# A change to a kernel

A Trainium2 kernel in raw Bass. Each change is traced through the code before it is run; then its result is given, and at the end why.

## The inputs

From the reference program:

~~~python
D_MODEL = 1024
BATCH = 1
SEQ = 1024
DEPTH = 2
N_ATTN_HEADS = 4
QK_NOPE_DIM = 128
QK_ROPE_DIM = 64
QK_HEAD_DIM = QK_NOPE_DIM + QK_ROPE_DIM
V_HEAD_DIM = 128
Q_RANK = 256
KV_RANK = 128
ATTN_WIDTH = N_ATTN_HEADS * V_HEAD_DIM
ROPE_THETA = 10000.0
Q_BLOCK = 128
CONV_CH = 512
CONV_WIDTH = 31
CONV_PAD = CONV_WIDTH // 2
D_MIX = ATTN_WIDTH + CONV_CH
IN_WIDTH = Q_RANK + KV_RANK + QK_ROPE_DIM + 2 * CONV_CH
N_EXPERTS = 16
CAPACITY_FACTOR = 2
EXPERT_FF = 1024
N_MOD = 6
EPS = 1e-6
DEPTH_2 = 1
HG_HEADS = 4
HG_KDIM = 128
HG_VDIM = 128
HG_WIDTH = HG_HEADS * HG_KDIM
CHUNK = 32
LRU_WIDTH = 512
LRU_BLOCKS = 8
LRU_BLOCK_DIM = LRU_WIDTH // LRU_BLOCKS
CONV_WIDTH_2 = 4
LRU_C = 8.0
D_MIX_2 = HG_WIDTH + LRU_WIDTH
D_IN = 4 * HG_WIDTH + 2 * LRU_WIDTH
D_FF = -(-8 * D_MODEL // (3 * 256)) * 256
_drawn_inputs = setup_inputs
def setup_inputs(seed=0):
    out = dict(first_inputs(seed))
    for name, value in second_inputs(seed + 1).items():
        if name != "x":
            out[name + "_2"] = value
    return out
def setup_inputs(seed=0):
    import zlib
    import numpy as np
    out = dict(_drawn_inputs(seed))
    spreads = {}
    factors = {'norm1_g': 4.03,
     'b_ada': 3.274,
     'q_latent_g': 8.0,
     'kv_latent_g': 4.405,
     'q_head_g': 8.0,
     'k_head_g': 8.0,
     'conv_b': 6.992,
     'conv_norm_g': 3.014,
     'conv_norm_b': 8.0,
     'norm2_g': 2.926,
     'mix_norm_w_2': 3.621,
     'hg_norm_w_2': 24.519,
     'lru_ba_2': 47.559,
     'lru_bx_2': 29.464,
     'ffn_norm_w_2': 13.245,
     'final_norm_w_2': 7.475,
     'conv_b_2': 4.688}
    for name, (base, spread) in spreads.items():
        noise = np.random.default_rng([zlib.crc32(name.encode()), seed]).standard_normal(out[name].shape)
        drawn = base * np.exp(spread * noise) if base else spread * noise
        out[name] = __import__('jax').numpy.asarray(drawn.astype(out[name].dtype))
    for name, factor in factors.items():
        out[name] = (out[name] * factor).astype(out[name].dtype)
    return out
~~~

## The kernel

This version passes the check below. Parts that the changes do not touch are left out, as marked.

~~~python
from contextlib import ExitStack, contextmanager
import numpy as np
import concourse.bass as bass
from concourse import mybir
F32 = mybir.dt.float32
F32R = mybir.dt.float32r
I32 = mybir.dt.int32
U32 = mybir.dt.uint32
ALU = mybir.AluOpType
ACT = mybir.ActivationFunctionType
AX = mybir.AxisListType
P = 128
S = 1024
D = 1024
DT = D // P
# ... lines 16 to 51 left out
HG = 4
# ... lines 53 to 87 left out
    def wait(self, n=None):
# ... lines 89 to 92 left out
def build(nc, A, stop=99, depth=DEPTH):
    sem_names = {}
    with ExitStack() as top:
        def sb(name, shape, dt=F32, ctx=top):
            return ctx.enter_context(nc.sbuf_tensor(name, shape, dt))
# ... lines 98 to 129 left out
        sq_sum = sb("sq_sum", [P, S])
# ... lines 131 to 141 left out
        def setup():
            with ExitStack() as ctx:
# ... lines 144 to 161 left out
                zeroed, sq_done, sq_added = sem("su_zeroed"), sem("su_sq_done"), sem("su_sq_added")
                mod_cols = psum[:, 7, 0:DEPTH * N_MOD * DT].rearrange("p (i b j) -> p i b j", b=ADA_BUFS, j=HALF // P)
                with nc.Block() as block:
# ... lines 165 to 185 left out
                    def _(pe):
                        pe.sem_inc(rows_turned, 1)
                        pe.sem_inc(w_used, 4)
# ... lines 189 to 211 left out
                    def _(act):
# ... lines 213 to 223 left out
                        for k in range(DT):
                            if k >= 2:
                                act.wait_ge(sq_added, max(1, k - 2))
                            act.activation(red[:, k % 2, :], x[:, k, :], ACT.Square).then_inc(sq_done, 1)
# ... lines 228 to 237 left out
                    def _(dve):
                        ch = Chain(dve, dve_step)
                        dve.sem_inc(w_lo, 2 * ADA_BUFS)
# ... lines 241 to 263 left out
                        for k in range(1, DT):
                            dve.wait_ge(sq_done, k + 1)
                            if k > 1:
                                dve.wait_ge(sq_added, k - 1)
                            dve.tensor_tensor(sq_sum[:], red[:, 0, :] if k == 1 else sq_sum[:], red[:, k % 2, :],
                                              ALU.add).then_inc(sq_added, 1)
# ... lines 270 to 283 left out
        def norm_tensors(tag, ctx, room=None):
# ... lines 285 to 297 left out
        def norm_pe(pe, t):
            token_sums(pe, psum[:, 0, 0:TB], sq_sum).then_inc(t["summed"], 1)
# ... lines 300 to 308 left out
        def split_tensors(tag, K, ctx):
# ... lines 310 to 312 left out
            for n in ("loaded", "split", "done", "read"):
# ... lines 314 to 320 left out
        def split_tile(eng, w, b, n):
# ... lines 322 to 324 left out
            eng.wait_ge(w["done"][b], used)
# ... lines 326 to 328 left out
        def split_tiles(pool, w, pairs):
            for b in range(2):
                pool.sem_inc(w["split"][b], 1)
# ... lines 332 to 340 left out
        def linear(pe, x_hi, x_lo, K, w, pairs, inputs, between=None):
            for b in range(2):
                pe.sem_inc(w["done"][b], 1)
            for part in range(2):
                if part and between is not None:
                    between()
                for b in range(2):
# ... lines 348 to 354 left out
                    if part:
                        mm.then_inc(w["done"][b], 1)
            with pe.Fori(1, pairs) as i:
                for b in range(2):
# ... lines 359 to 363 left out
                    mm.then_inc(w["done"][b], 1)
        def tile_of(t):
            return lambda n: t[bass.ds(n, 1)].rearrange("a p (k m) -> p (a k) m", m=P)
        def layer(l):
            with ExitStack() as ctx:
# ... lines 369 to 374 left out
                gate = (modl[:, 2, :], modl[:, 5, :])
                with ExitStack() as mixing:
# ... lines 377 to 395 left out
                    if stop > 3:
                        conv_norm_and_mix(l, lc, mix, gate[0])
                if stop > 4:
                    with own_semaphores():
                        experts_part(l, gain, shift[1], gate[1])
        def conv_taps(dve, lc, y, mix, step, done):
            at = [done]
            def more(n):
                for _ in range(n):
                    j, t = divmod(at[0], TAPS_PAD)
                    if t and at[0] > done:
                        dve.wait_ge(step, at[0] - done)
# ... lines 408 to 412 left out
        def project(l, lcols, modl, gain, lc, shift, lat, y, mix):
            with ExitStack() as ctx:
# ... lines 415 to 419 left out
                done, read = w["done"], w["read"]
# ... lines 421 to 423 left out
                with nc.Block() as block:
# ... lines 425 to 439 left out
                    def _(act):
                        act.sem_inc(read[0], 1)
# ... lines 442 to 450 left out
                        with act.Fori(0, CT) as j:
                            act.wait_ge(done[0], j + 2)
                            act.wait_ge(read[1], j + 1)
                            act.activation(sig, banks(0), ACT.Sigmoid).then_inc(read[0], 1)
                        with act.Fori(0, 2) as i:
                            for b in range(2):
                                act.wait_ge(done[b], i + CT + 2)
# ... lines 458 to 460 left out
                    def _(dve):
                        dve.sem_inc(read[1], 1)
# ... lines 463 to 483 left out
                        for j in range(CT):
                            dve.wait_ge(done[1], j + 2)
# ... lines 486 to 494 left out
        def heads(l, lc, lat, q, y, mix):
            q_nope, q_rope, k_nope, k_rope, v = q["q_nope"], q["q_rope"], q["k_nope"], q["k_rope"], q["v"]
            k_hi, k_lo, k_parts = q["k_hi"], q["k_lo"], q["k_parts"]
            with ExitStack() as ctx:
# ... lines 499 to 505 left out
                sq, rot = mix[:, 0:2, :], mix[:, 2, :]
# ... lines 507 to 510 left out
                names = ("w_in", "sq_done", "q_added", "lat_summed", "lat_root", "lat_rstd", "diag_done", "spread_done", "lat_done",
                         "summed", "prod", "raw_done", "v_prod", "v_copied", "row_root", "root_turned", "rstd", "q_scaled",
                         "turned", "sin_part", "cos_part", "roped", "k_done", "k_rounded", "k_split", "rope_split", "conv_step")
                (w_in, sq_done, q_added, lat_summed, lat_rooted, lat_inverted, diag_done, spread_done, lat_done,
# ... lines 515 to 526 left out
                with nc.Block() as block:
# ... lines 528 to 535 left out
                    def _(act):
                        for k in range(4):
# ... lines 538 to 541 left out
                            act.activation(sq[:, k % 2, :], lat[:, k, :], ACT.Square).then_inc(sq_done, 1)
# ... lines 543 to 545 left out
                        for n in range(len(tiles)):
# ... lines 547 to 549 left out
                            act.activation(sq[:, n % 2, :], banks(2 * (n % 2)), ACT.Square).then_inc(sq_done, 1)
# ... lines 551 to 577 left out
                    def _(dve):
# ... lines 579 to 581 left out
                        dve.wait_ge(sq_done, 2)
                        dve.tensor_tensor(sq[:, 0, :], sq[:, 0, :], sq[:, 1, :], ALU.add).then_inc(q_added, 1)
# ... lines 584 to 593 left out
                        dve.wait_ge(sq_done, 4)
# ... lines 595 to 604 left out
                        for n, (kind, j) in enumerate(tiles):
                            dve.wait_ge(sq_done, 5 + n)
# ... lines 607 to 636 left out
                    def _(pe):
                        def head_squares(n, k, first, last):
                            for half in range(2):
                                mm = pe.matmul(psum[0:2 * HEADS, 6 + half, :], sel[:, n, :], sq[:, k, half * HALF:(half + 1) * HALF],
# ... lines 641 to 652 left out
                        token_sums(pe, lat_sums[:, 0:TB], sq[:, 0, :]).then_inc(lat_summed, 1)
                        pe.wait_ge(sq_done, 3)
                        token_sums(pe, lat_sums[:, TB:2 * TB], sq[:, 0, :]).then_inc(lat_summed, 1)
                        pe.wait_ge(sq_done, 4)
# ... lines 657 to 664 left out
                        for n, (kind, j) in enumerate(tiles):
                            if n >= 2:
                                pe.wait_ge(sq_done, 3 + n)
# ... lines 668 to 677 left out
                            if n:
                                pe.wait_ge(sq_done, 4 + n)
                                head_squares(n - 1, (n - 1) % 2, False, False)
                        pe.wait_ge(sq_done, 4 + len(tiles))
# ... lines 682 to 702 left out
        def attend(lc, y, mix, q):
            q_nope, q_rope, v = q["q_nope"], q["q_rope"], q["v"]
            k_hi, k_lo, k_parts = q["k_hi"], q["k_lo"], q["k_parts"]
            with ExitStack() as ctx:
# ... lines 707 to 730 left out
                with nc.Block() as block:
# ... lines 732 to 773 left out
                    def _(pe):
# ... lines 775 to 783 left out
                        for b in range(2):
                            pe.sem_inc(pv_done[b], 1)
# ... lines 786 to 807 left out
                    def _(act):
                        def exps(h, slot, g, blk):
                            act.wait_ge(neg_done, g + 1)
                            act.activation(probs[:, slot, :], score_slot(slot), ACT.Exp, bias=neg_max[:, slot:slot + 1],
                                           scale=q["q_scale"][:, h, blk], accum_out=row_sum[:, slot:slot + 1]).then_inc(exp_done, 1)
                        for b in range(2):
                            act.sem_inc(copied[b], 1)
                            act.sem_inc(out_copied[b], 1)
                        exps(0, 0, 0, slice(0, 1))
                        exps(1, 1, 1, slice(0, 1))
                        with act.Fori(0, TB) as blk:
                            nxt = (blk + 1) % TB
                            for h in range(HEADS):
                                g = HEADS * blk + h
                                slot = h % 2
                                act.wait_ge(pv_done[slot], 2 * blk + h // 2 + 1)
                                for b in range(2):
                                    act.wait_ge(turned[b], g + 1)
                                    act.copy(probs_t[:, slot, b * (TB // 2):(b + 1) * (TB // 2), :],
                                             psum[:, 4 + b, :].rearrange("p (t m) -> p t m", m=P)).then_inc(copied[b], 1)
                                exps((h + 2) % HEADS, slot, g + 2, bass.ds(blk if h < 2 else nxt, 1))
                                act.wait_ge(pv_done[slot], 2 * blk + h // 2 + 2)
                                act.copy(mix[:, h, bass.ds(blk * P, P)], psum[:, 6 + slot, 0:P]).then_inc(out_copied[slot], 1)
                    @block.vector
                    def _(dve):
                        def maxima(h, slot, g, blk):
                            dve.wait_ge(scores_done, g + 1)
                            dve.reduce_max(row_max[:, slot:slot + 1], score_slot(slot), AX.X).then_inc(maxes, 1)
                            dve.wait_ge(maxes, g + 1)
                            dve.tensor_scalar(neg_max[:, slot:slot + 1], row_max[:, slot:slot + 1], q["q_neg"][:, h, blk], None,
                                              ALU.mult).then_inc(neg_done, 1)
                        def normalise(slot, g):
                            dve.wait_ge(exp_done, g + 1)
                            dve.reciprocal(inv_sum[:, slot:slot + 1], row_sum[:, slot:slot + 1]).then_inc(inv_done, 1)
                            dve.wait_ge(inv_done, g + 1)
                            dve.tensor_scalar(probs[:, slot, :], probs[:, slot, :], inv_sum[:, slot:slot + 1], None,
                                              ALU.mult).then_inc(probs_done, 1)
                        def conv_tap(blk, t):
                            if t:
                                dve.wait_ge(conv_step, n_conv * blk + t + 1)
                            tile, tap = (CT - 1, HEADS * blk + t) if t < HEADS else (CT - 2, blk + TAPS_PAD - TB)
                            acc = mix[:, HEADS + tile, :]
                            src = y[:, tile, bass.ds(tap, S)]
                            dve.scalar_tensor_tensor(out=acc, in0=src, scalar=taps[:, t:t + 1], in1=acc,
                                                     op0=ALU.mult, op1=ALU.add).then_inc(conv_step, 1)
                        dve.sem_inc(conv_step, 1)
                        maxima(0, 0, 0, slice(0, 1))
                        maxima(1, 1, 1, slice(0, 1))
                        normalise(0, 0)
                        with dve.Fori(0, TB) as blk:
                            nxt = (blk + 1) % TB
                            dve.wait_ge(taps_in, 2 * blk + 2)
                            dve.wait_ge(conv_step, n_conv * blk + 1)
                            for h in range(HEADS):
                                g = HEADS * blk + h
                                slot = h % 2
                                conv_tap(blk, h)
                                if h == HEADS - 1:
                                    conv_tap(blk, HEADS)
                                normalise(1 - slot, g + 1)
                                maxima((h + 2) % HEADS, slot, g + 2, bass.ds(blk if h < 2 else nxt, 1))
# ... lines 869 to 874 stand in the diff
                w = split_tensors("lo", DT, ctx)
                mix_hi, mix_lo = (sb(f"lo_mix_{n}", [P, DT, S], F32R, ctx) for n in ("hi", "lo"))
                names = ("means", "centred", "sq", "added", "var_sum", "root", "rstd", "diag", "spread", "scaled", "silu", "hi", "lo", "sq_done",
                         "sq_added")
                (means, centred, sq_done, added, var_sum, root, rstd, diag_done, spread_done, scaled, silu, hi_done,
                 lo_done, x_sq_done, x_sq_added) = [sem("cn_" + n) for n in names]
                rows = [mix[:, HEADS + j, :] for j in range(CT)]
                mean_banks, spread_banks, var_cols = banks(2), banks(6), psum[:, 2, 0:TB]
                tiles = tile_of(A["w_out"])
                with nc.Block() as block:
                    @block.sync
                    def _(sp):
# ... lines 887 to 893 stand in the diff
                        def variance():
                            pe.wait_ge(added, CT - 1)
                            token_sums(pe, var_cols, acc).then_inc(var_sum, 1)
                            spread(pe, spread_banks, diag, diag_done).then_inc(spread_done, 1)
                        for half in range(2):
                            for j in range(CT):
                                mm = pe.matmul(bank(2 + half), ones, rows[j][:, half * HALF:(half + 1) * HALF],
                                               start=j == 0, stop=j == CT - 1)
                        mm.then_inc(means, 1)
                        linear(pe, mix_hi, mix_lo, DT, w, DT // 2, lo_done, variance)
                    @block.vector
                    def _(dve):
                        def low_part(k):
                            dve.wait_ge(hi_done, k + 1)
                            dve.tensor_tensor(mix_lo[:, k, :], mix[:, k, :], mix_hi[:, k, :].bitcast(F32),
                                              ALU.subtract).then_inc(lo_done, 1)
                        def add(j):
                            dve.wait_ge(sq_done, j + 1)
                            if j > 1:
                                dve.wait_ge(added, j - 1)
                            dve.tensor_tensor(acc[:], sq[:, 0, :] if j == 1 else acc[:], sq[:, j % 2, :], ALU.add).then_inc(added, 1)
                        for b in range(2):
                            dve.sem_inc(w["read"][b], 1)
                        for k in range(HEADS):
                            low_part(k)
                        dve.wait_ge(means, 1)
                        for j in range(CT):
                            dve.scalar_tensor_tensor(out=rows[j], in0=mean_banks, scalar=-1.0 / CONV_CH, in1=rows[j],
                                                     op0=ALU.mult, op1=ALU.add).then_inc(centred, 1)
                            if j >= 2:
                                add(j - 1)
                        add(CT - 1)
                        dve.wait_ge(root, 1)
                        dve.reciprocal(stat[:, 1, :], stat[:, 0, :]).then_inc(rstd, 1)
                        dve.wait_ge(rstd, 1)
                        for b in range(TB):
                            dve.tensor_scalar(diag[:, b, :], ident, stat[:, 1, b:b + 1], None, ALU.mult).then_inc(diag_done, 1)
                        dve.wait_ge(spread_done, 1)
                        for j in range(CT):
                            dve.tensor_tensor(rows[j], rows[j], spread_banks, ALU.mult).then_inc(scaled, 1)
                            if j >= 2:
# ... lines 935 to 941 stand in the diff
                            act.copy(mix_hi[:, k, :], mix[:, k, :]).then_inc(hi_done, 1)
                        for j in range(CT):
                            act.wait_ge(centred, j + 1)
                            if j >= 2:
                                act.wait_ge(added, max(1, j - 2))
                            act.activation(sq[:, j % 2, :], rows[j], ACT.Square).then_inc(sq_done, 1)
                        act.wait_ge(var_sum, 1)
                        act.activation(stat[:, 0, :], var_cols, ACT.Sqrt, bias=EPS, scale=1.0 / CONV_CH).then_inc(root, 1)
                        for j in range(CT):
                            act.wait_ge(scaled, j + 1)
                            act.activation(rows[j], rows[j], ACT.Silu, scale=lc("conv_g")[:, j:j + 1],
# ... lines 953 to 959 stand in the diff
                mix_hi, mix_lo = (sb(f"{tag}_mix_{n}", [P, DT, S], F32R, ctx) for n in ("hi", "lo"))
                sq = sb(f"{tag}_sq", [P, 2, S], F32, ctx)
                hi_done, lo_done, x_back, sq_done, sq_added = [sem(f"{tag}_{n}") for n in (
                    "hi_done", "lo_done", "x_back", "sq_done", "sq_added")]
                with nc.Block() as block:
                    @block.sync
                    def _(sp):
                        for b in range(2):
                            sp.dma_start(w["raw"][b][:], tiles(b)).then_inc(w["loaded"][b], 16)
                        sp.wait_ge(lo_done, DT)
                        back(sp).then_inc(x_back, 16)
                        with sp.Fori(1, DT // 2) as i:
                            for b in range(2):
                                sp.wait_ge(w["split"][b], 2 * i + 1)
# ... lines 974 to 986 stand in the diff
                    @block.vector
                    def _(dve):
                        for b in range(2):
                            dve.sem_inc(w["read"][b], 1)
                        for k in range(DT):
                            dve.wait_ge(hi_done, k + 1)
                            dve.tensor_tensor(mix_lo[:, k, :], rows(k), mix_hi[:, k, :].bitcast(F32),
# ... lines 994 to 1006 stand in the diff
                    xn = x[:, bass.ds(2 * i + b, 1), :].rearrange("p a s -> p (a s)")
                    if gate is None:
                        ins = dve.tensor_tensor(xn, banks(4 * b), xn, ALU.add)
                    else:
# ... lines 1011 to 1020 stand in the diff
                slot_gate = sb("slot_gate", [P, EXPERTS], F32, ctx)
                with ExitStack() as running:
                    raw = [sb(f"ex_raw{i}", [P, 4, HALF], F32, running) for i in range(RAW)]
                    hi, lo = ([sb(f"ex_{n}{i}", [P, 4, HALF], F32R, running) for i in range(SPLIT_EARLY)] for n in ("hi", "lo"))
                    loaded = [sem(f"ex_loaded{i}") for i in range(RAW)]
                    w_hi, w_lo = sem("ex_w_hi"), sem("ex_w_lo")
                    pieces = (expert_pieces(l), raw, hi, lo, loaded, w_hi, w_lo)
                    route(l, gain, shift, slots, slot_gate, pieces)
                    if stop > 5:
                        run_experts(slots, slot_gate, pieces)
                if stop > 5:
                    combine(gate)
        def load_ahead(sp, e, j, pieces):
            load_piece, raw, _, _, loaded, _, w_lo = pieces
            split = sp.snap(sp.to_reg(PIECES * e + j + 1))
            sp.wait_ge(w_lo, 1)
            sp.wait_ge(w_lo, split)
            ahead = j + RAW
            load_piece(sp, raw[j % RAW], e + ahead // PIECES, ahead % PIECES).then_inc(loaded[j % RAW], 16)
        def route(l, gain, shift, slots, slot_gate, pieces):
            load_piece, raw, hi, lo, loaded, w_hi, w_lo = pieces
            with ExitStack() as ctx:
                h = sb("rt_h", [P, DT, S], F32, ctx)
                rows = sb("rt_rows", [P, 2, D], F32, ctx)
                t = norm_tensors("n2", ctx, rows[:, 0, :])
                w_r = sb("w_r", [P, DT, EXPERTS], F32, ctx)
                logit = sq_sum[0:EXPERTS, :]
                aff = sb("aff", [P, TB, EXPERTS], F32, ctx)
                stat = sb("rt_stat", [P, 3, TB], F32, ctx)
                assert CAP == P and S // 2 == HALF
                halves = sb("rt_halves", [P, TB // 2, 2, EXPERTS], F32, ctx)
                aff_t = sq_sum[0:2 * EXPERTS, 0:HALF]
                best = sb("best", [2 * EXPERTS, CAP], F32, ctx)
                place = sb("place", [2 * EXPERTS, CAP], U32, ctx)
                place_f = sb("place_f", [2 * EXPERTS, CAP], F32, ctx)
                chosen = sb("chosen", [P, 2, 2, EXPERTS], F32, ctx)
                pick = sb("rt_pick", [P, 3, EXPERTS], F32, ctx)
                part = sb("rt_part", [P, 2, DT, P], F32, ctx)
                names = ("w_in", "scaled", "h_ready", "logits", "logit_copied", "turned", "soft", "exp_done", "aff_done",
                         "aff_turned", "aff_copied", "step", "place_done", "back", "chosen", "flipped", "slots_done", "zeroed", "rows_out")
                (w_in, scaled, h_ready, logits, logit_copied, turned, soft, exp_done, aff_done, aff_turned, aff_copied, step,
                 place_done, back, chosen_done, flipped, slots_done, zeroed, rows_out) = [sem("rt_" + n) for n in names]
                part_in = [sem(f"rt_part_in{b}") for b in range(2)]
                row_turned = [sem(f"rt_row_turned{b}") for b in range(2)]
                row_copied = [sem(f"rt_row_copied{b}") for b in range(2)]
                flip_psum = psum[:, 4, 0:4 * EXPERTS].rearrange("p (a b e) -> p a b e", a=2, b=2)
                soft_psum = psum[:, 4, 0:TB * EXPERTS].rearrange("p (t e) -> p t e", e=EXPERTS)
                with nc.Block() as block:
                    @block.sync
                    def _(sp):
                        sp.dma_start(w_r[:], A["w_router"][bass.ds(l, 1)].rearrange("a (k p) e -> p (a k) e", p=P)).then_inc(w_in, 16)
                        sp.sem_inc(rows_out, 32)
                        with sp.Fori(0, TB) as i:
                            sp.dma_start(moe_rows[bass.ds(i * P, P), :], zero_row[:]).then_inc(zeroed, 16)
                        for j in range(RAW):
                            load_piece(sp, raw[j], 0, j).then_inc(loaded[j], 16)
                        for j in range(SPLIT_EARLY):
                            load_ahead(sp, 0, j, pieces)
# ... lines 1079 to 1095 left out
                    def _(act):
                        for b in range(2):
                            act.sem_inc(row_copied[b], 1)
# ... lines 1099 to 1156 left out
                    def _(pe):
                        for b in range(2):
                            pe.sem_inc(row_turned[b], 1)
# ... lines 1160 to 1202 left out
        def run_experts(slots, slot_gate, pieces):
            _, raw, hi, lo, loaded, w_hi, w_lo = pieces
            with ExitStack() as ctx:
# ... lines 1206 to 1226 left out
                with nc.Block() as block:
# ... lines 1228 to 1237 left out
                    def _(pool):
# ... lines 1239 to 1243 left out
                        def scatter(e, count, written, left):
# ... lines 1245 to 1251 left out
                            pool.sem_inc(ye_free, 1)
                        pool.sem_inc(ye_free, 1)
# ... lines 1254 to 1350 left out
                    def _(dve):
# ... lines 1352 to 1365 left out
                            dve.tensor_tensor(hid_lo[:, four(f), :], in_bank(hid_bank[f]), hid_hi[:, four(f), :].bitcast(F32),
                                              ALU.subtract).then_inc(hid_lo_done, 1)
                        def output(e):
                            dve.wait_ge(w_used, PIECES * e + PIECES)
                            dve.wait_ge(ye_free, e + 1)
                            for o in range(2):
                                dve.tensor_scalar(ye[:, o * HALF:(o + 1) * HALF], bank(6 + o), slot_gate[:, bass.ds(e, 1)], None,
                                                  ALU.mult).then_inc(ye_done, 1)
                        def expert(e, more):
                            for j in range(PARTS, PIECES + PARTS):
                                if j < PIECES or more:
                                    split_lo(e, j)
                                if j == 6:
                                    hidden(e, 0)
                                if j == 8:
                                    hidden_lo(e, 0)
                                if j == 10:
                                    hidden(e, 1)
                                    if more:
                                        rows_lo(e + 1)
                                if j == 12:
                                    hidden_lo(e, 1)
                                if j == 14:
                                    output(e)
                        dve.sem_inc(ye_done, 2)
                        rows_lo(0)
                        for j in range(SPLIT_EARLY, PARTS):
                            split_lo(0, j)
                        with dve.Fori(0, last) as e:
                            expert(e, True)
                        expert(last, False)
        def combine(gate):
            with ExitStack() as ctx:
                rows = [sb(f"cb_rows{b}", [P, TB, 2 * P], F32, ctx) for b in range(2)]
                loaded = [sem(f"cb_loaded{b}") for b in range(2)]
                turned = [sem(f"cb_turned{b}") for b in range(2)]
                read = [sem(f"cb_read{b}") for b in range(2)]
                sq = sb("cb_sq", [P, 2, S], F32, ctx)
                sq_done, sq_added = sem("cb_sq_done"), sem("cb_sq_added")
                with nc.Block() as block:
                    @block.sync
                    def _(sp):
                        for n in range(DT // 2):
                            if n >= 2:
                                sp.wait_ge(turned[1], n)
                            sp.dma_start(rows[n % 2][:], moe_rows[:, 2 * n * P:2 * (n + 1) * P].rearrange(
                                "(t p) m -> p t m", p=P)).then_inc(loaded[n % 2], 16)
                    @block.tensor
                    def _(pe):
                        for j in range(2):
                            pe.sem_inc(turned[j], 1)
                        with pe.Fori(0, DT // 4) as i:
                            for b in range(2):
                                pe.wait_ge(loaded[b], 16 * i + 16)
                                for j in range(2):
                                    pe.wait_ge(read[j], 2 * i + b + 1)
                                    for t in range(TB):
                                        mm = pe.transpose(banks(4 * j)[:, t * P:(t + 1) * P], rows[b][:, t, j * P:(j + 1) * P], ident)
# ... lines 1424 to 1433 stand in the diff
                            dve.sem_inc(read[b], 1)
                        add_to_x(dve, turned, read, gate, (sq, sq_done, sq_added))
        def second(out):
            def s2(name):
                return scols[:, SC[name][0]:SC[name][1]]
            with ExitStack() as ctx:
                mix = sb("mix2", [P, DT, S], F32, ctx)
                with ExitStack() as before:
                    qfg = sb("qfg", [P, 3, HG, S], F32, before)
                    last = sb("hg_last", [P, HG, NCH], F32, before)
                    lru, v, lru_x, kd = x[:, 0:LT, :], x[:, LT:LT + HG, :], mix[:, 0:LT, :], mix[:, LT:LT + HG, :]
                    project2(mix, qfg, lru_x, lru, v, kd, last, s2)
                    if stop > 8:
                        mixers(mix, qfg, lru_x, lru, v, kd, last, s2)
                if stop > 10:
                    mix_out("so", tile_of(A["w_out_2"]), lambda k: mix[:, k, :] if k < HG else lru[:, k - HG, :],
                            lambda sp: sp.dma_start(x[:], x_rows.rearrange("(k p) s -> p k s", p=P)))
            if stop > 11:
                feed_forward(s2("ffn_norm"))
            if stop > 12:
                final_norm(out, s2("final"))
        def scale_rows(dve, dst, gain, done):
            for k in range(DT):
                dve.scalar_tensor_tensor(out=dst[:, k, :], in0=x[:, k, :], scalar=gain[:, k:k + 1], in1=banks(2),
                                         op0=ALU.mult, op1=ALU.mult).then_inc(done, 1)
        def split_norm_act(act, full, hi, scaled, hi_done):
            for k in range(DT):
                act.wait_ge(scaled, k + 1)
                act.copy(hi[:, k, :], full[:, k % 2, :]).then_inc(hi_done, 1)
        def split_norm_dve(dve, full, gain, hi, lo, scaled, hi_done, lo_done):
            def low_part(k):
                dve.wait_ge(hi_done, k + 1)
                dve.tensor_tensor(lo[:, k, :], full[:, k % 2, :], hi[:, k, :].bitcast(F32), ALU.subtract).then_inc(lo_done, 1)
            for k in range(DT):
                if k >= 2:
                    low_part(k - 2)
                    dve.wait_ge(lo_done, k - 1)
                dve.scalar_tensor_tensor(out=full[:, k % 2, :], in0=x[:, k, :], scalar=gain[:, k:k + 1], in1=banks(2),
                                         op0=ALU.mult, op1=ALU.mult).then_inc(scaled, 1)
            low_part(DT - 2)
            low_part(DT - 1)
        def project2(mix, qfg, lru_x, lru_g, v, kd, last, s2):
            q, f, g = (qfg[:, i, :, :] for i in range(3))
            with ExitStack() as ctx:
                xn_hi, xn_lo = (sb("xn_" + n, [P, DT, S], F32R, ctx) for n in ("hi", "lo"))
                t = norm_tensors("n3", ctx, mix[:, 4, :])
                full = mix[:, 0:2, :]
                cum, diff = g[:, 0:2, :], g[:, 2:4, :]
                lb = sb("hg_lb", [P, 3, HG], F32, ctx)
                reset = mix[:, 3, :]
                w = split_tensors("p2", DT, ctx)
                done, read = w["done"], w["read"]
                names = ("scaled", "hi_done", "lo_done", "x_out", "lb", "lb_act", "reset", "keys", "logs", "cums", "grow",
                         "shrink", "diffs", "tail", "q_dec", "k_state", "k_dec")
                (scaled, hi_done, lo_done, x_out, lbs, lb_act, reset_done, keys, logs, cums, grow, shrink, diffs, tail, q_dec,
                 k_state, k_dec) = [sem("p2_" + n) for n in names]
                groups = [(ACT.Sigmoid, f), (ACT.Silu, q), (ACT.Copy, lru_x), (ACT.Copy, v), (ACT.Gelu_apprx_tanh, lru_g), (ACT.Silu, g)]
                n_pairs = len(groups) * HG // 2
                with nc.Block() as block:
# ... lines 1493 to 1508 left out
                    def _(act):
                        def take(n):
                            func, dst = groups[n // HG]
                            act.wait_ge(done[n % 2], n // 2 + 2)
# ... lines 1513 to 1521 left out
                        for b in range(2):
                            act.sem_inc(read[b], 1)
# ... lines 1524 to 1585 left out
        def mixers(mix, qfg, lru_x, lru, v, kd, last, s2):
            q, ks, g = (qfg[:, i, :, :] for i in range(3))
            with ExitStack() as ctx:
# ... lines 1589 to 1596 left out
                sq = sb("hc_sq", [P, HG, P], F32, ctx)
# ... lines 1598 to 1622 left out
                with nc.Block() as block:
# ... lines 1624 to 1631 left out
                    def _(pool):
# ... lines 1633 to 1651 left out
                        for done in (scores, ks_turned, v_turned):
                            pool.wait_ge(done, 1)
                        stage(1)
                        with pool.Fori(0, LT) as j:
                            for slot in range(2):
# ... lines 1657 to 1661 left out
                                for done in (scores, ks_turned, v_turned):
                                    pool.wait_ge(done, taken)
# ... lines 1664 to 1681 left out
                    def _(pe):
# ... lines 1683 to 1698 left out
                        for done in (inter, update):
                            pe.sem_inc(done, CPB)
                        for b in range(2):
                            pe.sem_inc(out_turned[b], 1)
# ... lines 1703 to 1747 left out
                    def _(act):
# ... lines 1749 to 1757 left out
                        def outputs(t):
                            act.wait_ge(inter, CPB * t + 2 * CPB)
                            act.copy(v[:, :, block_of(act, t)], heads_of(out_bank)).then_inc(summed, 1)
                            for h in range(HG):
                                act.activation(sq[:, h, :], psum[:, out_bank, h * P:(h + 1) * P], ACT.Square,
# ... lines 1763 to 1765 left out
                        act.sem_inc(out_copied, 1)
# ... lines 1767 to 1791 left out
                    def _(dve):
# ... lines 1793 to 1827 left out
                        dve.sem_inc(state_done, 1)
                        dve.sem_inc(lru_step, 1)
                        for b in range(2):
                            dve.sem_inc(gated[b], 1)
# ... lines 1832 to 1883 left out
        def feed_forward(gain):
# ... lines 1885 to 1887 left out
            with ExitStack() as ctx:
# ... lines 1889 to 1897 left out
                names = ("scaled", "hi_done", "lo_done", "hid_hi_done", "hid_done", "wd_loaded", "wd_split", "sq_done", "sq_added")
                scaled, hi_done, lo_done, hid_hi_done, hid_done, wd_loaded, wd_split, sq_done, sq_added = [sem("ff_" + n) for n in names]
                down_done = [sem(f"ff_down_done{b}") for b in range(2)]
                down_read = [sem(f"ff_down_read{b}") for b in range(2)]
                done, read = w["done"], w["read"]
                gate_banks, up_banks, down_banks = 0, 4, (2, 6)
                with nc.Block() as block:
# ... lines 1905 to 1922 left out
                    def _(pool):
# ... lines 1924 to 1935 left out
                        for b in range(2):
                            pool.sem_inc(w["split"][b], 1)
                        pool.sem_inc(wd_split, 1)
# ... lines 1939 to 1944 left out
                        for j in range(G):
                            pool.wait_ge(done[j], G * groups + 1)
# ... lines 1947 to 1952 left out
                    def _(pe):
                        def first_up():
                            for part in range(2):
                                for b, out in ((0, gate_banks), (1, up_banks)):
# ... lines 1957 to 1963 left out
                                    if part:
                                        mm.then_inc(done[b], 1)
                        def up(g, tiles=range(G)):
                            for j in tiles:
                                for b, out in ((0, gate_banks), (1, up_banks)):
# ... lines 1969 to 1973 left out
                                    mm.then_inc(done[b], 1)
# ... lines 1975 to 1985 left out
                        for b in range(2):
                            pe.sem_inc(done[b], 1)
                        for b in range(2):
                            pe.sem_inc(down_done[b], 2 * per_group)
# ... lines 1990 to 1999 left out
                    def _(act):
                        def gates(g, slot):
                            for j in range(G):
                                n = G * g + j
                                act.wait_ge(done[0], n + 2)
# ... lines 2005 to 2009 left out
                        act.sem_inc(read[0], 1)
# ... lines 2011 to 2015 left out
                        for o in range(DT):
                            act.wait_ge(down_read[o % 2], per_group * (groups - 1) + o // 2 + 2)
                            if o >= 2:
                                act.wait_ge(sq_added, max(1, o - 2))
                            act.activation(full[:, o % 2, :], x[:, o, :], ACT.Square).then_inc(sq_done, 1)
                    @block.vector
                    def _(dve):
                        def hidden(g, slot):
                            for j in range(G):
                                n = G * g + j
                                dve.wait_ge(done[1], n + 2)
# ... lines 2027 to 2031 left out
                        def add_square(o):
                            dve.wait_ge(sq_done, o + 1)
                            if o > 1:
                                dve.wait_ge(sq_added, o - 1)
                            dve.tensor_tensor(sq_sum[:], full[:, 0, :] if o == 1 else sq_sum[:], full[:, o % 2, :],
                                              ALU.add).then_inc(sq_added, 1)
                        def add(g, square=False):
                            for o in range(DT):
# ... lines 2040 to 2042 left out
                                if square and o >= 2:
                                    add_square(o - 1)
                            if square:
                                add_square(DT - 1)
                        dve.sem_inc(read[1], 1)
                        dve.sem_inc(hid_done, 1)
                        for b in range(2):
                            dve.sem_inc(down_read[b], 1)
# ... lines 2051 to 2178 left out
~~~

## The check

Each version is built for the chip and then run in the instruction-level simulator with its race detector on. The run must end, and the outputs must be finite and agree with the reference within bounds. A version can fail by a data race, a semaphore race, a deadlock, NaN or inf, wrong values, a read of memory that it has not written, or a refusal by the build. The simulator fills memory that was never written with NaN and refuses most reads of bytes that still belong to an earlier tile. The race detector takes semaphore waits and drains, with what follows from them, as order. Queue order serves between TensorE's matmuls and transposes, except in the row-tile case below; on another engine it does not order a compute instruction's write after an earlier compute instruction's read, whatever the distance. It also counts as data races, when nothing orders them, two engines on one PSUM bank and 32-partition quadrant, reads included; two matmuls from different row tiles of one tiling mode into one bank and quadrant; and two Pool instructions in which different Q7 cores both read or both write the same 16 partitions, the cores being counted from each operand's start partition. A wait on an engine's compute instruction covers its earlier compute instructions. Most reads of SBUF or PSUM bytes last written under another tensor's name are refused, padding included.

## Change 1, to the kernel above

~~~diff
--- before.py
+++ after.py
@@ -869,6 +869,7 @@
         def conv_norm_and_mix(l, lc, mix, gate):
             with ExitStack() as ctx:
                 sq = sb("cn_sq", [P, 2, S], F32, ctx)
+                x_sq = sb("cn_x_sq", [P, 2, S], F32, ctx)
                 acc = sb("cn_acc", [P, S], F32, ctx)
                 stat = sb("cn_stat", [P, 2, TB], F32, ctx)
                 diag = sb("cn_diag", [P, TB, P], F32, ctx)
@@ -887,7 +888,7 @@
                         stream_tiles(sp, lambda n: tiles(n + l * DT), w, DT // 2)
                     @block.gpsimd
                     def _(pool):
-                        pool.memset(sq_sum[:], 0.0).then_inc(x_sq_added, 1)
+                        clear_squares(pool, x_sq, x_sq_added)
                         split_tiles(pool, w, DT // 2)
                     @block.tensor
                     def _(pe):
@@ -935,7 +936,7 @@
                                 low_part(HEADS + j - 2)
                         for j in (CT - 2, CT - 1):
                             low_part(HEADS + j)
-                        add_to_x(dve, w["done"], w["read"], gate, (sq, x_sq_done, x_sq_added))
+                        add_to_x(dve, w["done"], w["read"], gate, (x_sq, x_sq_done, x_sq_added))
                     @block.scalar
                     def _(act):
                         for k in range(HEADS):
@@ -953,7 +954,7 @@
                                            bias=lc("conv_nb")[:, j:j + 1]).then_inc(silu, 1)
                             act.wait_ge(silu, j + 1)
                             act.copy(mix_hi[:, HEADS + j, :], rows[j]).then_inc(hi_done, 1)
-                        square_added(act, w["read"], sq, x_sq_done)
+                        square_added(act, w["read"], x_sq, x_sq_done, x_sq_added)
         def mix_out(tag, tiles, rows, back):
             with ExitStack() as ctx:
                 w = split_tensors(tag, DT, ctx)
@@ -974,13 +975,13 @@
                                 sp.dma_start(w["raw"][b][:], tiles(2 * i + b)).then_inc(w["loaded"][b], 16)
                     @block.gpsimd
                     def _(pool):
-                        pool.memset(sq_sum[:], 0.0).then_inc(sq_added, 1)
+                        clear_squares(pool, sq, sq_added)
                         split_tiles(pool, w, DT // 2)
                     @block.scalar
                     def _(act):
                         for k in range(DT):
                             act.copy(mix_hi[:, k, :], rows(k)).then_inc(hi_done, 1)
-                        square_added(act, w["read"], sq, sq_done)
+                        square_added(act, w["read"], sq, sq_done, sq_added)
                     @block.tensor
                     def _(pe):
                         linear(pe, mix_hi, mix_lo, DT, w, DT // 2, lo_done)
@@ -994,13 +995,23 @@
                                               ALU.subtract).then_inc(lo_done, 1)
                         dve.wait_ge(x_back, 16)
                         add_to_x(dve, w["done"], w["read"], None, (sq, sq_done, sq_added))
-        def square_added(act, read, sq, sq_done):
+        def clear_squares(pool, sq, sq_added):
+            pool.memset(sq[:, 1, :], 0.0).then_inc(sq_added, 1)
+            pool.memset(sq_sum[:], 0.0).then_inc(sq_added, 1)
+        def square_added(act, read, sq, sq_done, sq_added):
+            act.sem_inc(sq_done, 1)
             with act.Fori(0, DT // 2) as i:
                 for b in range(2):
                     act.wait_ge(read[b], i + 2)
+                    act.wait_ge(sq_added, 2 * i + b + 2)
                     act.activation(sq[:, b, :], x[:, bass.ds(2 * i + b, 1), :].rearrange("p a s -> p (a s)"),
                                    ACT.Square).then_inc(sq_done, 1)
         def add_to_x(dve, done, read, gate, squares):
+            sq, sq_done, sq_added = squares
+            def add_square(n, b):
+                dve.wait_ge(sq_done, n + 1)
+                dve.wait_ge(sq_added, n + 2)
+                dve.tensor_tensor(sq_sum[:], sq_sum[:], sq[:, 1 - b, :], ALU.add).then_inc(sq_added, 1)
             with dve.Fori(0, DT // 2) as i:
                 for b in range(2):
                     dve.wait_ge(done[b], i + 2)
@@ -1011,10 +1022,8 @@
                         ins = dve.scalar_tensor_tensor(out=xn, in0=banks(4 * b), scalar=gate[:, bass.ds(2 * i + b, 1)],
                                                        in1=xn, op0=ALU.mult, op1=ALU.add)
                     ins.then_inc(read[b], 1)
-                    sq, sq_done, sq_added = squares
-                    dve.wait_ge(sq_done, 2 * i + b + 1)
-                    dve.wait_ge(sq_added, 2 * i + b + 1)
-                    dve.tensor_tensor(sq_sum[:], sq_sum[:], sq[:, b, :], ALU.add).then_inc(sq_added, 1)
+                    add_square(2 * i + b, b)
+            add_square(DT, 0)
         def experts_part(l, gain, shift, gate):
             with ExitStack() as ctx:
                 slots = sb("slots", [P, EXPERTS], U32, ctx)
@@ -1424,10 +1433,10 @@
                                     mm.then_inc(turned[j], 1)
                     @block.gpsimd
                     def _(pool):
-                        pool.memset(sq_sum[:], 0.0).then_inc(sq_added, 1)
+                        clear_squares(pool, sq, sq_added)
                     @block.scalar
                     def _(act):
-                        square_added(act, read, sq, sq_done)
+                        square_added(act, read, sq, sq_done, sq_added)
                     @block.vector
                     def _(dve):
                         for b in range(2):
~~~

### Trace

1. Hunks in order.
 - `conv_norm_and_mix` gains `x_sq`, `[P, 2, S]` F32, 8 KiB per partition.
 - Its Pool queue calls `clear_squares(pool, x_sq, x_sq_added)` in place of the single memset of `sq_sum`.
 - `add_to_x` and `square_added` there receive `x_sq` instead of `sq`, the latter also `x_sq_added`.
 - `mix_out` makes the same calls with its own `sq`, `sq_done`, `sq_added`.
 - `clear_squares` is new: it memsets `sq[:, 1, :]`, then `sq_sum`, each adding 1 to `sq_added`.
 - `square_added` adds a `sem_inc(sq_done, 1)` and a wait on `sq_added`.
 - `add_to_x` adds squares one trip late through `add_square(n, b)`, with a tail call `add_square(DT, 0)`.
 - `combine` makes the same calls as `mix_out`.

2. Counting `sq_added`. The Pool engine gives 1 and 2. Each `add_square` gives one more, so after add n the value is n+3. The lowest waits are `2 * i + b + 2` on ScalarE and `n + 2` on VectorE, both 2 at n=0. Can a wait of 2 be met by one memset plus something else? The only other increments are VectorE's, and the first of them stands behind `dve.wait_ge(sq_added, n + 2)` with n=0, so 2 means both memsets. Nobody waits for 1, so it does not matter that the two memsets share a semaphore.

3. Counting `sq_done`. `act.sem_inc(sq_done, 1)` gives 1 and square n gives n+2. Could the sequencer increment be confused with a square's? It is executed before the first activation is dispatched on the same queue, and that activation can only bring the value to 2. The waits are `n + 1`: 1 at n=0 (the seed), 2 at n=1 (square 0), 9 at n=8 (square 7). In `conv_norm_and_mix` earlier ScalarE copies may still be running at the seed, but the wait for 1 relies on no ScalarE data.

4. VectorE by hand.
 - n=0, b=0: `done[0]` at 2, x tile 0 updated, `read[0]` goes to 2. Then it waits `sq_done` 1 and `sq_added` 2 and adds `sq[:, 1, :]`. Who wrote that slot? The Pool memset of 0.0, complete at `sq_added` 2. The sum stays 0 and `sq_added` becomes 3.
 - n=1, b=1: it waits `sq_done` 2 and `sq_added` 3 and adds slot 0, square 0. `sq_added` becomes 4.
 - n=4, b=0: waits 5 and 6, adds slot 1, which holds square 3. `sq_added` becomes 7.
 - n=7, b=1: waits 8 and 9, adds slot 0, square 6. `sq_added` becomes 10.
 - Tail n=8, b=0: waits 9 and 10, adds slot 1, square 7. `sq_added` becomes 11.
 Squares 0 to 7 are each added once, in the old order, after a zero. Each in-place step on `sq_sum` waits for the previous step's own completion, as the Trainium skill's Vector engine page asks for a read after write on one engine.

5. ScalarE by hand, on slot reuse. Does square n overwrite a slot still being read? Square n writes slot n%2. The last reader of that slot is add n-1, reading square n-2 or the zero. Its completion makes `sq_added` n+2, and the wait is exactly `2 * i + b + 2`.
 - n=0 waits 2: slot 0 has no earlier contents in this block.
 - n=1 waits 3: add 0 has read the zeroed slot 1, and it followed the memset, so both the read and the Pool write are ordered before it.
 - n=5 waits 7, reached by add 4, which read square 3 in slot 1.
 - n=7 waits 9, reached by add 6, which read square 5 in slot 1.
 Write after read is thus closed by the new wait on every trip.

6. Now the x tile. Square n reads x tile n after `act.wait_ge(read[b], i + 2)`. `read[b]` starts at 1 from `dve.sem_inc` and the update of tile n adds one. VectorE may now update tile n+1 before square n runs, which touches other bytes and the other `read`. Can it raise the same `read[b]` again first? The update of tile n+2 follows add n+1's wait `sq_done >= n+2`, which is square n. So the value is no more than one trip ahead, and a monotone count would satisfy the wait correctly in any case.

7. Does the chain cycle? Add n needs square n-1; square n-1 needs update n-1, earlier on VectorE, and add n-2, earlier as well. Square n needs update n and add n-1, and neither needs square n. At the start, add 0 needs only the seed and the memsets. In `conv_norm_and_mix` the seed is put after the ScalarE Silu loop, whose waits are on `scaled` and on its own `silu`; VectorE issues all four `scaled` multiplications and finishes its low parts before `add_to_x`, and those wait on `hi_done`, given before the seed. The Pool memsets wait for nothing visible. No cycle appears.

8. Why `x_sq` is separate: in `conv_norm_and_mix` the Pool memset runs at the block's start, while ScalarE writes `sq[:, 1, :]` for `rows[1]`. With the memset on `x_sq[:, 1, :]` the bytes are disjoint. In `mix_out` and `combine`, `sq` has no other printed user. `acc`, not `sq_sum`, takes the convolution sums, so zeroing `sq_sum` early meets no reader there.

9. Space for the extra 8 KiB. Visible in `conv_norm_and_mix`: x 32, mix 32, `mix_hi` and `mix_lo` 64, `sq` 8, `x_sq` 8, `acc` 4, `diag` 4, `sq_sum` 4, and 24 for split tiles if they are three kinds in two slots of 4 KiB: 180 KiB. The top-level and layer constants stand in left-out lines, so the total cannot be formed. `project2` gives a comparison: x 32, mix 32, `qfg` 48, `xn_hi`/`xn_lo` 64, split tiles 24, `sq_sum` 4 make 204 in passing code, against about 208 usable. Top-level constants still allocated in `project2` are therefore small. Even a surviving `y` of somewhat over 16 KiB would bring the tensors visible in this block to about 197. A refusal for space looks unlikely.

10. Legality and names. A Pool memset of F32 SBUF is legal, and both memsets start at partition 0, so each Q7 core keeps its partitions. The VectorE add has both SBUF inputs from partition 0. `1 - b` is a Python integer inside the loop, and `2 * i + b + 2` is the same kind of expression as the waits already there. In the tail `DT` is a plain integer. `squares` is unpacked before `add_square` is defined, and all three printed callers pass the new fifth argument.

11. Memory never written: slot 1 is read first at add 0 after its memset, slot 0 first at add 1 after square 0. `sq_sum` is zeroed before add 0, and `x_sq` is read only under its own name.

12. Weighing. No printed wait falls short and no count goes beyond its increments. The riskiest new access is the early read of `sq[:, 1, :]` at n=0 with its overwrite by square 1. `dve.wait_ge(sq_added, n + 2)` closes the read, and `act.wait_ge(sq_added, 2 * i + b + 2)` closes the overwrite. The remaining doubt is the unprinted SBUF total. The forecast is that the version passes.

Verdict before the run: it passes the check (chance of passing: 92 in 100).

### Result

The version passed the check.

## Why change 1 passed

A near version failed with a data race:

~~~text
RaceCondition: Single-core race (core 0)
WRITE(cn_sq) without proper synchronization with prior op WRITE(cn_sq) which is Pool instruction #133, but this WRITE is only synchronized with Pool instructions through #132.
Prior Instruction I-2454 :  PL Memset out=[dt.float32@cn_sq_set+1024:[[2048, 128], [1, 1024]]] mode=Const constant=0  update:S[cn_sq_added]++1
Current Instruction I-2873 : ACT Activation wait:S[cn_centred]>=2 out=[dt.float32@cn_sq_set+1024:[[2048, 128], [1, 1024]]] in=[dt.float32@mix_set+5120:[[8192, 128], [1, 1024]], 0, 1, 0] func=ActivationFunctionType.Square  update:S[cn_sq]++1
~~~

From that version to this one (the hunks that bear on the fault; 2 others are left out):

~~~diff
--- before.py
+++ after.py
@@ -870,4 +870,5 @@
             with ExitStack() as ctx:
                 sq = sb("cn_sq", [P, 2, S], F32, ctx)
+                x_sq = sb("cn_x_sq", [P, 2, S], F32, ctx)
                 acc = sb("cn_acc", [P, S], F32, ctx)
                 stat = sb("cn_stat", [P, 2, TB], F32, ctx)
@@ -888,5 +889,5 @@
                     @block.gpsimd
                     def _(pool):
-                        clear_squares(pool, sq, x_sq_added)
+                        clear_squares(pool, x_sq, x_sq_added)
                         split_tiles(pool, w, DT // 2)
                     @block.tensor
@@ -936,5 +937,5 @@
                         for j in (CT - 2, CT - 1):
                             low_part(HEADS + j)
-                        add_to_x(dve, w["done"], w["read"], gate, (sq, x_sq_done, x_sq_added))
+                        add_to_x(dve, w["done"], w["read"], gate, (x_sq, x_sq_done, x_sq_added))
                     @block.scalar
                     def _(act):
@@ -954,5 +955,5 @@
                             act.wait_ge(silu, j + 1)
                             act.copy(mix_hi[:, HEADS + j, :], rows[j]).then_inc(hi_done, 1)
-                        square_added(act, w["read"], sq, x_sq_done)
+                        square_added(act, w["read"], x_sq, x_sq_done, x_sq_added)
         def mix_out(tag, tiles, rows, back):
             with ExitStack() as ctx:
@@ -998,9 +999,10 @@
             pool.memset(sq[:, 1, :], 0.0).then_inc(sq_added, 1)
             pool.memset(sq_sum[:], 0.0).then_inc(sq_added, 1)
-        def square_added(act, read, sq, sq_done):
+        def square_added(act, read, sq, sq_done, sq_added):
             act.sem_inc(sq_done, 1)
             with act.Fori(0, DT // 2) as i:
                 for b in range(2):
                     act.wait_ge(read[b], i + 2)
+                    act.wait_ge(sq_added, 2 * i + b + 2)
                     act.activation(sq[:, b, :], x[:, bass.ds(2 * i + b, 1), :].rearrange("p a s -> p (a s)"),
                                    ACT.Square).then_inc(sq_done, 1)
~~~

The risk lies in when slot 1 is zeroed. In `conv_norm_and_mix`, Pool runs `clear_squares` at the start of the block without a wait. ScalarE meanwhile squares the convolution rows into `sq[:, j % 2, :]`. Its j=1 square waits only for `act.wait_ge(centred, j + 1)`, which no Pool instruction raises. The line `x_sq = sb("cn_x_sq", [P, 2, S], F32, ctx)` and its use in `clear_squares(pool, x_sq, x_sq_added)` keep the two writes on different bytes.

The near version called `clear_squares(pool, sq, x_sq_added)`. The message names that pair: Memset I-2454 on `cn_sq` at +1024, and the Activation I-2873 with `S[cn_centred]>=2` on the same 1024 elements. The deciding rule, from the stated check and the message, is that two engines' writes to the same bytes need a semaphore order. The kernel before the change had Pool clear only `sq_sum`, so no such pair existed.

The near version also lacked `act.wait_ge(sq_added, 2 * i + b + 2)`. From the code, that is no second fault: square n still waits by `act.wait_ge(read[b], i + 2)` for the update of tile n, which VectorE issues after add n-1, and by the stated check a wait on an engine's compute instruction covers its earlier compute instructions. The run stopped at the first race and does not test this (not run). Here add n-1 brings the count to n+2, exactly what square n waits for.

On a chip. No chip run of this version is shown, and a pass in the simulator leaves that open.

The trace in hindsight. Step 8 decided the case: it sets the Pool memset against ScalarE's square of `rows[1]` and finds disjoint bytes through `x_sq`, the pair the near version's message names. Step 5 closes slot reuse; recounted, square 5 waits for 7, given by add 4, and square 7 waits for 9, given by add 6. Steps 5 and 12 credit the new wait with this order and miss that it already stood: the wait on `read[b]` for the update of tile n covers add n-1, which is earlier on VectorE, so the new wait states the order directly but is not what the pass depends on. Step 4's tail waits for 9 and 10 and leaves 11, as the code gives. Step 12 ranks the slot reuse first and leaves out the separate buffer, though step 8 has it. Step 9 rested on left-out lines and guessed the split tiles at 24 KiB and the size of `y`; the result settles that the build had room.

To carry over. When a change adds an early Pool clear to a scratch buffer, list every other writer of that buffer in the same block and find the semaphore that orders each one after the clear, or the separate allocation that makes the order unnecessary. When the consumer is moved one trip later, recount the producer's wait for slot reuse as well.
